# A change to a kernel

A Trainium2 kernel in Tile. Each change is traced through the code before it is run; then its result is given, and at the end why.

## The reference

~~~python
import math
import jax, jax.numpy as jnp
from jax import lax
import numpy as np
D_MODEL = 1024
BATCH = 1
SEQ = 1024
DEPTH = 2
CHUNK = 64
MEM_LEN = 256
N_MIXERS = 2
N_A = (DEPTH + 1) // 2
N_B = DEPTH // 2
D_LRU = D_MODEL // 2
LRU_BLOCKS = 8
LRU_BLK = D_LRU // LRU_BLOCKS
CONV_WIDTH = 4
LRU_C = 8.0
FOX_HEADS = 8
FOX_HD = 64
FOX_WIDTH = FOX_HEADS * FOX_HD
Q_BLOCK = 128
XA_HEADS = 4
XA_HD = 128
XA_WIDTH = XA_HEADS * XA_HD
D_FF = 4 * D_MODEL
EPS = 1e-6
NEG_INF = -1e30
kernel_name = "hybrid_rglru_fox_memxattn_trunk"
def rms_norm(x, g):
    xf = x.astype(jnp.float32)
    y = xf * lax.rsqrt(jnp.mean(xf * xf, axis=-1, keepdims=True) + EPS)
    return (y * g.astype(jnp.float32)).astype(x.dtype)
def _lin_combine(left, right):
    a1, b1 = left
    a2, b2 = right
    return a1 * a2, a2 * b1 + b2
def rglru_group(h, w_in, conv_w, conv_b, w_r, b_r, w_i, b_i, lam):
    B, S, _ = h.shape
    proj = h @ w_in
    u, gate, xq = jnp.split(proj, [D_LRU, 2 * D_LRU], axis=-1)
    u = lax.conv_general_dilated(
        u, conv_w[:, None, :].astype(u.dtype), window_strides=(1,),
        padding=[(CONV_WIDTH - 1, 0)], dimension_numbers=("NWC", "WIO", "NWC"),
        feature_group_count=D_LRU) + conv_b
    ub = u.reshape(B, S, LRU_BLOCKS, LRU_BLK)
    r = jax.nn.sigmoid(jnp.einsum("bsnc,ncd->bsnd", ub, w_r).reshape(B, S, D_LRU) + b_r)
    i = jax.nn.sigmoid(jnp.einsum("bsnc,ncd->bsnd", ub, w_i).reshape(B, S, D_LRU) + b_i)
    log_a = -LRU_C * r.astype(jnp.float32) * jax.nn.softplus(-lam.astype(jnp.float32))
    a = jnp.exp(log_a)
    b = jnp.sqrt(-jnp.expm1(2.0 * log_a)) * (i.astype(jnp.float32) * u.astype(jnp.float32))
    _, hs = lax.associative_scan(_lin_combine, (a, b), axis=1)
    y = hs.astype(h.dtype) * jax.nn.gelu(gate, approximate=True)
    return y, xq
def fox_group(h, w_in, b_f, q_gain, k_gain):
    B, S, _ = h.shape
    n_qb = S // Q_BLOCK
    proj = h @ w_in
    q, k, v, f_logit, xq = jnp.split(
        proj, [FOX_WIDTH, 2 * FOX_WIDTH, 3 * FOX_WIDTH, 3 * FOX_WIDTH + FOX_HEADS], axis=-1)
    q = rms_norm(q.reshape(B, S, FOX_HEADS, FOX_HD), q_gain)
    k = rms_norm(k.reshape(B, S, FOX_HEADS, FOX_HD), k_gain)
    v = v.reshape(B, S, FOX_HEADS, FOX_HD)
    log_f = jax.nn.log_sigmoid(f_logit.astype(jnp.float32) + b_f.astype(jnp.float32))
    c = jnp.cumsum(log_f, axis=1).transpose(0, 2, 1)
    kh = k.transpose(0, 2, 1, 3)
    vh = v.transpose(0, 2, 1, 3)
    q_blocks = q.reshape(B, n_qb, Q_BLOCK, FOX_HEADS, FOX_HD).transpose(1, 0, 3, 2, 4)
    c_blocks = c.reshape(B, FOX_HEADS, n_qb, Q_BLOCK).transpose(2, 0, 1, 3)
    q_pos = jnp.arange(S, dtype=jnp.int32).reshape(n_qb, Q_BLOCK)
    k_pos = jnp.arange(S, dtype=jnp.int32)
    scale = 1.0 / math.sqrt(FOX_HD)
    def one_block(args):
        qb, cb, pos = args
        s = jnp.einsum("bhqd,bhkd->bhqk", qb, kh).astype(jnp.float32) * scale
        s = s + cb[..., :, None] - c[:, :, None, :]
        s = jnp.where(pos[:, None] >= k_pos[None, :], s, NEG_INF)
        p = jax.nn.softmax(s, axis=-1)
        return jnp.einsum("bhqk,bhkd->bhqd", p.astype(vh.dtype), vh)
    o = lax.map(one_block, (q_blocks, c_blocks, q_pos))
    o = o.transpose(1, 0, 3, 2, 4).reshape(B, S, FOX_WIDTH)
    return o, xq
def memory_group(xq, mem, g_mem, w_kv, q_gain, k_gain):
    B, S, _ = xq.shape
    M = mem.shape[1]
    kv = rms_norm(mem, g_mem) @ w_kv
    k, v = jnp.split(kv, [XA_WIDTH], axis=-1)
    q = rms_norm(xq.reshape(B, S, XA_HEADS, XA_HD), q_gain)
    k = rms_norm(k.reshape(B, M, XA_HEADS, XA_HD), k_gain)
    v = v.reshape(B, M, XA_HEADS, XA_HD)
    s = jnp.einsum("bshd,bmhd->bhsm", q, k).astype(jnp.float32) * (1.0 / math.sqrt(XA_HD))
    p = jax.nn.softmax(s, axis=-1)
    o = jnp.einsum("bhsm,bmhd->bshd", p.astype(v.dtype), v)
    return o.reshape(B, S, XA_WIDTH)
def sqrelu_mlp(h, w1, w2):
    return jnp.square(jax.nn.relu(h @ w1)) @ w2
def setup_inputs(seed: int = 0) -> dict:
    key = jax.random.key(seed)
    ks = jax.random.split(key, 32)
    f32 = jnp.float32
    def nrm(k, shape, fan_in):
        return jax.random.normal(k, shape, f32) * (fan_in ** -0.5)
    def gain(k, shape):
        return 1.0 + 0.05 * jax.random.normal(k, shape, f32)
    def small(k, shape):
        return 0.02 * jax.random.normal(k, shape, f32)
    x = jax.random.normal(ks[0], (BATCH, SEQ, D_MODEL), f32)
    mem = jax.random.normal(ks[1], (BATCH, MEM_LEN, D_MODEL), f32)
    a_c = jax.random.uniform(ks[2], (N_A, D_LRU), f32, 0.9, 0.999)
    s_lam = a_c ** (1.0 / LRU_C)
    lru_lambda = jnp.log(s_lam) - jnp.log1p(-s_lam)
    return {
        "x": x,
        "mem": mem,
        "norm_mix": gain(ks[3], (DEPTH, D_MODEL)),
        "norm_mem": gain(ks[4], (DEPTH, D_MODEL)),
        "w_mem_kv": nrm(ks[5], (DEPTH, D_MODEL, 2 * XA_WIDTH), D_MODEL),
        "xa_q_gain": gain(ks[6], (DEPTH, XA_HD)),
        "xa_k_gain": gain(ks[7], (DEPTH, XA_HD)),
        "w_out": nrm(ks[8], (DEPTH, D_LRU + XA_WIDTH, D_MODEL), D_LRU + XA_WIDTH),
        "norm_mlp": gain(ks[9], (DEPTH, D_MODEL)),
        "w_mlp_in": nrm(ks[10], (DEPTH, D_MODEL, D_FF), D_MODEL),
        "w_mlp_out": nrm(ks[11], (DEPTH, D_FF, D_MODEL), D_FF),
        "w_in_a": nrm(ks[12], (N_A, D_MODEL, 2 * D_LRU + XA_WIDTH), D_MODEL),
        "conv_w": nrm(ks[13], (N_A, CONV_WIDTH, D_LRU), CONV_WIDTH),
        "conv_b": small(ks[14], (N_A, D_LRU)),
        "w_rgate": nrm(ks[15], (N_A, LRU_BLOCKS, LRU_BLK, LRU_BLK), LRU_BLK),
        "b_rgate": small(ks[16], (N_A, D_LRU)),
        "w_igate": nrm(ks[17], (N_A, LRU_BLOCKS, LRU_BLK, LRU_BLK), LRU_BLK),
        "b_igate": small(ks[18], (N_A, D_LRU)),
        "lru_lambda": lru_lambda,
        "w_in_b": nrm(ks[19], (N_B, D_MODEL, 3 * FOX_WIDTH + FOX_HEADS + XA_WIDTH), D_MODEL),
        "b_forget": jax.random.uniform(ks[20], (N_B, FOX_HEADS), f32, 1.0, 6.0),
        "fox_q_gain": gain(ks[21], (N_B, FOX_HD)),
        "fox_k_gain": gain(ks[22], (N_B, FOX_HD)),
    }
def reference(x, mem, norm_mix, norm_mem, w_mem_kv, xa_q_gain, xa_k_gain, w_out,
              norm_mlp, w_mlp_in, w_mlp_out, w_in_a, conv_w, conv_b, w_rgate, b_rgate,
              w_igate, b_igate, lru_lambda, w_in_b, b_forget, fox_q_gain, fox_k_gain):
    for layer in range(DEPTH):
        h = rms_norm(x, norm_mix[layer])
        j = layer // N_MIXERS
        if layer % N_MIXERS == 0:
            y_mix, xq = rglru_group(h, w_in_a[j], conv_w[j], conv_b[j], w_rgate[j], b_rgate[j],
                                    w_igate[j], b_igate[j], lru_lambda[j])
        else:
            y_mix, xq = fox_group(h, w_in_b[j], b_forget[j], fox_q_gain[j], fox_k_gain[j])
        y_mem = memory_group(xq, mem, norm_mem[layer], w_mem_kv[layer],
                             xa_q_gain[layer], xa_k_gain[layer])
        x = x + jnp.concatenate([y_mix, y_mem], axis=-1) @ w_out[layer]
        x = x + sqrelu_mlp(rms_norm(x, norm_mlp[layer]), w_mlp_in[layer], w_mlp_out[layer])
    return x
_drawn_inputs = setup_inputs
def setup_inputs(seed=0):
    import zlib
    import numpy as np
    out = dict(_drawn_inputs(seed))
    spreads = {}
    factors = {'norm_mem': 8.0,
     'xa_q_gain': 8.0,
     'xa_k_gain': 8.0,
     'b_rgate': 34.062,
     'b_igate': 29.835,
     'fox_q_gain': 22.446,
     'fox_k_gain': 22.699}
    for name, (base, spread) in spreads.items():
        noise = np.random.default_rng([zlib.crc32(name.encode()), seed]).standard_normal(out[name].shape)
        drawn = base * np.exp(spread * noise) if base else spread * noise
        out[name] = __import__('jax').numpy.asarray(drawn.astype(out[name].dtype))
    for name, factor in factors.items():
        out[name] = (out[name] * factor).astype(out[name].dtype)
    return out
~~~

## The kernel

This version passes the check below. Parts that the changes do not touch are left out, as marked.

~~~python
import math
from collections import deque
from contextlib import ExitStack
import concourse.bass as bass
import concourse.tile as tile
from concourse import mybir
from concourse.masks import make_identity
from concourse._compat import with_exitstack
F32 = mybir.dt.float32
F32R = mybir.dt.float32r
I32 = mybir.dt.int32
AF = mybir.ActivationFunctionType
ALU = mybir.AluOpType
AX = mybir.AxisListType
PSUM = bass.MemoryType.PSUM
DRAM = bass.MemoryType.DRAM
P = 128
S = 1024
D = 1024
H = 512
KD = 8
M = 256
DFF = 4096
EPS = 1e-6
# ... lines 25 to 27 left out
MAGIC = 12582912.0
BIG = 3.0e38
GELU_C = math.sqrt(2.0 / math.pi)
PCOLS = {}
def _layout():
    n = 0
    for name, w in (
        ("gmix0", 8), ("gmix1", 8), ("gmem0", 8), ("gmem1", 8), ("gmlp0", 8), ("gmlp1", 8),
        ("xq0", 1), ("xq1", 1), ("xk0", 1), ("xk1", 1), ("conv", 16), ("convb", 4),
        ("br", 4), ("bi", 4), ("lam", 4), ("fq", 1), ("fk", 1), ("bf", 8),
    ):
        PCOLS[name] = (n, w)
        n += w
    return n
NPAR = _layout()
class Slots:
    def __init__(self, tiles):
        self.free_ = deque(tiles)
        self.low = len(tiles)
    def get(self):
        t = self.free_.popleft()
        self.low = min(self.low, len(self.free_))
        return t
    def put(self, *ts):
        for t in ts:
            self.free_.append(t)
def drain(g):
    for _ in g:
        pass
def advance(g, n=1):
    live = True
    for _ in range(n):
        if next(g, StopIteration) is StopIteration:
            live = False
            break
    return live
def weave(main, side, rate):
    acc = 0.0
    for _ in main:
        acc += rate
        k = int(acc)
        acc -= k
        advance(side, k)
def chain(*gs):
    for g in gs:
        yield from g
PRM = {
    "nz": 4,
    "xorder": 0,
    "in_a0": 0.3, "xq0": 0.7, "in_u1": 1.0,
    "in_g1": 1.0, "xq1": 1.0, "op0": 1.0, "op1": 0.3,
    "fp00": 1.0, "mid": 1.2, "fp10": 0.8, "fp11": 1.0, "opx": 0.8, "opl": 0.5,
    "cp_xa0": 0, "cp_xa1": 0, "cp_xb0": 0, "cp_xb1": 0, "cp_f00": 0, "cp_f01": 0, "cp_f10": 0, "cp_f11": 0,
    "cp_kv0": 0, "cp_kv1": 0,
    "pa": (1, 3), "pb0": (), "pb1": (), "pb2": (), "pm0": (), "pm1": (),
}
class Builder:
    NR = 58
    NF = 25
    FW = 515
    PB = {"pj": 2, "s": 2, "pt": 3, "o": 1}
    def __init__(self, ctx, tc, ins, out):
        self.tc, self.nc, self.ins, self.out = tc, tc.nc, ins, out
        nc = self.nc
        cst = ctx.enter_context(tc.tile_pool(name="cst", bufs=1))
        self.sm = ctx.enter_context(tc.tile_pool(name="sm", bufs=2))
        self.ps = ctx.enter_context(tc.tile_pool(name="ps", bufs=1, space=PSUM))
        self.dr = ctx.enter_context(tc.tile_pool(name="dr", bufs=1, space=DRAM))
        self.cst = cst
        self.R = Slots([cst.tile([P, 512], F32R, name=f"r{i}") for i in range(self.NR)])
        self.F = Slots([cst.tile([P, self.FW], F32, name=f"f{i}") for i in range(self.NF)])
        self.wraw = [cst.tile([P, 1056], F32, name=f"wr{i}") for i in range(2)]
        self.whi = [cst.tile([P, 1056], F32R, name=f"wh{i}") for i in range(3)]
        self.wlo = [cst.tile([P, 1056], F32R, name=f"wl{i}") for i in range(3)]
        self.par = cst.tile([P, NPAR], F32, name="par")
        nc.sync.dma_start(self.par, ins["par"])
        self.ident = cst.tile([P, P], F32, name="ident")
        make_identity(nc, self.ident)
        self.ones = cst.tile([P, P], F32, name="ones")
        nc.vector.memset(self.ones, 1.0)
        self.cD = cst.tile([P, 1], F32, name="cD")
        nc.vector.memset(self.cD, 1.0 / D)
        self.grp = None
        self.grp_prev, self.grp_cur = [], []
        self.plan = []
        self.wpos = self.wload = self.wrawn = 0
        self.rs_tok = [None, None]
# ... lines 115 to 117 left out
        self.uid = 0
        self.pool_parts = PRM["pa"]
        self.done = set()
        self.hid = {}
# ... lines 122 to 127 left out
    def nm(self, s):
        self.uid += 1
        return f"{s}_{self.uid}"
    def pc(self, name, i=0, n=1):
        a = PCOLS[name][0] + i
        return self.par[:, a:a + n]
    def psum(self, tag):
        return self.ps.tile([P, 512], F32, tag=tag, bufs=self.PB[tag], name=self.nm("ps" + tag))
    def small(self, n, tag, bufs=2):
        return self.sm.tile([P, n], F32, tag=tag, bufs=bufs, name=self.nm(tag))
    def after(self, later, earlier):
        self.tc.add_manual_dep(
            later.ins, earlier.ins.name,
            mybir.DependencyInfo(mybir.DependencyClass.NoSync, mybir.DependencyReason.DATA),
            reason="order")
    def tab(self, grp, *a, **k):
        i = self.nc.scalar.activation(*a, **k)
        if grp != self.grp:
            self.grp = grp
            self.grp_prev, self.grp_cur = self.grp_cur, []
            for p in self.grp_prev:
                self.after(i, p)
        else:
            self.after(i, self.grp_cur[0])
        self.grp_cur.append(i)
        return i
    def _wbuf(self, i, bufs):
        return bufs[i % len(bufs)][:, :self.plan[i][1]]
    def _wraw(self, upto):
        while self.wrawn < min(len(self.plan), upto):
            i = self.wrawn
            self.nc.sync.dma_start(self._wbuf(i, self.wraw), self.plan[i][0])
            self.wrawn += 1
    def _wsplit(self, upto):
        nc = self.nc
        while self.wload < min(len(self.plan), upto):
            i = self.wload
            self._wraw(i + 1)
            n = self.plan[i][1]
            parts = self.plan[i][2]
            raw, hi, lo = (self._wbuf(i, b) for b in (self.wraw, self.whi, self.wlo))
            for q in range(parts):
                s = slice(q * n // parts, (q + 1) * n // parts)
                nc.scalar.activation(hi[:, s], raw[:, s], AF.Copy)
                eng = nc.gpsimd if q in self.pool_parts else nc.vector
                eng.tensor_tensor(lo[:, s], raw[:, s], hi[:, s].bitcast(F32), ALU.subtract)
            self.wload += 1
            self._wraw(self.wload + 2)
    def wnext(self):
        i = self.wpos
        self.wpos += 1
        self._wsplit(i + 3)
        return self._wbuf(i, self.whi), self._wbuf(i, self.wlo)
    def wpair(self):
        i = self.wpos
        self.wpos += 2
        self._wsplit(i + 3)
        return [(self._wbuf(j, self.whi), self._wbuf(j, self.wlo)) for j in (i, i + 1)]
    def mm(self, out, terms):
        n = len(terms)
        for j, (a, b) in enumerate(terms):
            self.nc.tensor.matmul(out, lhsT=a, rhs=b, start=(j == 0), stop=(j == n - 1))
    def mmq(self, out, terms, q):
        n = len(terms)
        for j, (a, b) in enumerate(terms):
            self.nc.tensor.matmul(out, lhsT=a, rhs=b, start=(j == 0), stop=(j == n - 1))
            if (j + 1) % q == 0 and j + 1 < n:
                yield
    @staticmethod
    def t3(ah, al, bh, bl):
        return [(ah, bh), (ah, bl), (al, bh)]
    def rsqrt(self, v, n, tag):
        nc = self.nc
        y = self.small(n, tag)
        t = self.small(n, tag + "t")
        nc.vector.tensor_scalar(y.bitcast(I32), v.bitcast(I32), -0.5, float(0x5F3759DF), ALU.mult, ALU.add)
        for _ in range(3):
            nc.vector.tensor_tensor(t, y, y, ALU.mult)
            nc.vector.scalar_tensor_tensor(t, t, -0.5, v, ALU.mult, ALU.mult)
            nc.vector.scalar_tensor_tensor(y, t, 1.5, y, ALU.add, ALU.mult)
        return y
    def log1p_exp_negabs(self, z, n, tag):
        nc = self.nc
        V = nc.vector
# ... lines 212 to 237 left out
    def sqacc(self, k, h, xt, eng=None):
        nc = self.nc
        sq = self.F.get()
        nc.scalar.activation(sq[:, :H], xt, AF.Square)
        if k == 0:
            self.ss[h] = sq
        else:
            (eng or nc.gpsimd).tensor_tensor(self.ss[h][:, :H], self.ss[h][:, :H], sq[:, :H], ALU.add)
            self.F.put(sq)
    def split(self, xt, g, n=H):
        hi, lo = self.R.get(), self.R.get()
        self.nc.scalar.activation(hi[:, :n], xt, AF.Copy, scale=g)
        self.nc.vector.scalar_tensor_tensor(lo[:, :n], xt, g, hi[:, :n].bitcast(F32), ALU.mult, ALU.subtract)
        return hi, lo
    def split_sb(self, src, n=H):
        hi, lo = self.R.get(), self.R.get()
        self.nc.scalar.activation(hi[:, :n], src, AF.Copy)
        self.nc.vector.tensor_tensor(lo[:, :n], src, hi[:, :n].bitcast(F32), ALU.subtract)
        return hi, lo
    def norm_fin(self, h, bcast):
        drain(self.norm_fin_g(h, bcast))
    def norm_fin_g(self, h, bcast):
        nc = self.nc
        ss = self.ss[h]
        st = self.psum("o")
        for t in range(4):
            self.mm(st[:, t:t + 1], [(ss[:, t * P:(t + 1) * P], self.cD)])
        self.vx[h] = self.small(4, f"vx{h}")
        nc.vector.tensor_scalar(self.vx[h], st[:, :4], EPS, None, ALU.add)
        self.rs_tok[h] = self.rsqrt(self.vx[h], 4, f"rst{h}")
        self.F.put(ss)
        if bcast:
            yield
            dg = self.F.get()
            for t in range(4):
                nc.vector.tensor_scalar(dg[:, t * P:(t + 1) * P], self.ident, self.rs_tok[h][:, t:t + 1], None, ALU.mult)
            pb = self.psum("o")
            self.mm(pb, [(self.ones, dg[:, :H])])
            self.rsb[h] = dg
            nc.scalar.activation(dg[:, :H], pb, AF.Copy)
    def load_x(self, k, h, src):
        x = self.F.get()
        self.nc.sync.dma_start(x[:, :H], src[k, :, h * H:(h + 1) * H])
        return x
    def norm_split(self, h, g, src, stats):
        xs = self.xg[h] = []
        for k in range(8):
            x = self.load_x(k, h, src)
            if stats:
                self.sqacc(k, h, x[:, :H])
            xs.append(self.split(x[:, :H], self.pc(g, k)))
            self.F.put(x)
            yield
    def xg_free(self, h):
        for hi, lo in self.xg[h]:
            self.R.put(hi, lo)
    def tok_proj(self, xs, t, ws, n):
        ps = self.psum("pj")
        c = slice(t * P, (t + 1) * P)
        terms = []
        for k in range(8):
            wh, wl = ws[k // 4]
            s = slice((k % 4) * n, (k % 4 + 1) * n)
            terms += self.t3(xs[k][0][:, c], xs[k][1][:, c], wh[:, s], wl[:, s])
        yield from self.mmq(ps[:, :n], terms, 12)
        return ps
    def raw_stats(self, ps, raw, st, hd, dve):
        nc = self.nc
        if dve:
            nc.vector.tensor_copy(raw, ps[:, :M])
        else:
            nc.scalar.activation(raw, ps[:, :M], AF.Copy)
        sq = self.F.get()
        nc.scalar.activation(sq[:, :M], raw, AF.Square)
        nc.vector.reduce_sum(st, sq[:, :M].rearrange("p (a b) -> p a b", b=hd), AX.X)
        self.F.put(sq)
    def plan_kv(self, l, idx=range(8)):
        for c in idx:
            self.plan.append((self.ins["wkv"][l * 8 + c], 1024, 4))
    def kv(self, l):
        nc = self.nc
# ... lines 319 to 324 left out
        for i in range(4):
            a, b = self.R.get(), self.R.get()
            rel += [a, b]
            for j in range(2):
# ... lines 329 to 332 left out
                xs.append((a[:, s], b[:, s]))
            sq = ss if i == 0 else self.F.get()
            nc.scalar.activation(sq[:, :H], raw[i][:, :H], AF.Square)
            if i:
                nc.gpsimd.tensor_tensor(ss[:, :H], ss[:, :H], sq[:, :H], ALU.add)
                self.F.put(sq)
        self.F.put(*raw)
# ... lines 340 to 345 left out
        for c in range(2):
            ws = self.wpair()
            for t in range(2):
                ps = yield from self.tok_proj(xs, t, ws, M)
                self.raw_stats(ps, kn[t][:, c * M:(c + 1) * M], kst[:, t * 4 + c * 2:t * 4 + c * 2 + 2], P, PRM[f"cp_kv{l}"])
                yield
        st = self.psum("o")
# ... lines 353 to 364 left out
        for t in range(2):
            v3 = kn[t][:, :H].rearrange("p (a b) -> p a b", b=P)
            nc.vector.tensor_tensor(v3, v3, rk[:, t * 4:(t + 1) * 4].unsqueeze(2).broadcast_to([P, 4, P]), ALU.mult)
        self.vM = [(self.R.get(), self.R.get()) for _ in range(2)]
        for c in range(2):
# ... lines 370 to 383 left out
            kt = self.R.get()
            nc.scalar.activation(kt[:, :M], pt[:, :M], AF.Copy, scale=gkq)
            nc.vector.scalar_tensor_tensor(kt[:, M:], pt[:, :M], gkq, kt[:, :M].bitcast(F32), ALU.mult, ALU.subtract)
            self.kT.append(kt)
        self.F.put(*kn)
    def kv_free(self):
        self.R.put(*self.kT)
        for a, b in self.vM:
            self.R.put(a, b)
    def xq_proj(self, h, l=0):
        nc = self.nc
        raw = [self.F.get() for _ in range(4)]
        st = self.small(16, "xst", 1)
        for c in range(2):
            ws = self.wpair()
            for t in range(4):
                ps = yield from self.tok_proj(self.xg[h], t, ws, M)
                self.raw_stats(ps, raw[t][:, c * M:(c + 1) * M], st[:, t * 4 + c * 2:t * 4 + c * 2 + 2], P, PRM[f"cp_x{'ab'[l]}{h}"])
                yield
        ve = self.small(4, "fve", 1)
        nc.vector.tensor_scalar(ve, self.vx[h], EPS, None, ALU.mult)
        for t in range(4):
            s4 = st[:, t * 4:(t + 1) * 4]
            nc.vector.tensor_scalar(s4, s4, 1.0 / 128, ve[:, t:t + 1], ALU.mult, ALU.add)
        r = self.rsqrt(st, 16, "xr")
        for t in range(4):
            v3 = raw[t][:, :H].rearrange("p (a b) -> p a b", b=P)
            nc.gpsimd.tensor_tensor(v3, v3, r[:, t * 4:(t + 1) * 4].unsqueeze(2).broadcast_to([P, 4, P]), ALU.mult)
        self.xraw = raw
    def xattn(self, h):
        nc = self.nc
        raw = self.xraw
        xqs = []
        for hd in range(4):
            pt = self.psum("pt")
            for t in range(4):
                nc.tensor.transpose(pt[:, t * P:(t + 1) * P], raw[t][:, hd * P:(hd + 1) * P], self.ident)
            xqs.append(self.split_sb(pt))
            yield
        self.F.put(*raw)
        pts = [[], []]
        def scores(pr):
            for t in range(4):
                sp = self.psum("s")
                for j in range(2):
                    qh, ql = xqs[2 * pr + j]
                    kt = self.kT[2 * pr + j]
                    c = slice(t * P, (t + 1) * P)
                    self.mm(sp[:, j * M:(j + 1) * M], self.t3(qh[:, c], ql[:, c], kt[:, :M], kt[:, M:]))
                nb = self.small(2, "xnb")
                nc.vector.reduce_max(nb, sp.rearrange("p (a b) -> p a b", b=M), AX.X)
                nc.vector.tensor_scalar(nb, nb, -1.0, None, ALU.mult)
                p = self.F.get()
                sm = self.small(2, "xsm")
                for j in range(2):
# ... lines 439 to 442 left out
                for j in range(2):
                    nc.gpsimd.tensor_scalar(p[:, j * M:(j + 1) * M], p[:, j * M:(j + 1) * M], rc[:, j:j + 1], 0.0, ALU.mult, ALU.add)
                pts[pr].append(p)
                yield
# ... lines 447 to 449 left out
        def values(pr):
            pend = None
            o = None
            def pv(hd, mt, ph, pl, o):
                vh, vl = self.vM[mt]
                c = slice(hd * P, (hd + 1) * P)
                for q, (a, b) in enumerate(self.t3(vh[:, c], vl[:, c], ph, pl)):
                    nc.tensor.matmul(o, lhsT=a, rhs=b, start=(mt == 0 and q == 0), stop=(mt == 1 and q == 2))
                self.R.put(ph, pl)
                if mt == 1:
                    ys.append(self.split_sb(o))
            for j in range(2):
                hd = 2 * pr + j
                for mt in range(2):
# ... lines 464 to 466 left out
                    ph, pl = self.split_sb(pt)
                    if pend is not None:
                        pv(*pend)
                    if mt == 0:
# ... lines 471 to 477 left out
        a, b = scores(1), values(0)
        live = True
        while live:
            x1, x2 = advance(a), advance(b)
            live = x1 or x2
            yield
        yield from values(1)
    def plan_st(self, name, idx):
        for i in idx:
            self.plan.append((self.ins[name][i], 1024, 1))
    def plan_mv(self, name, idx=range(4)):
        for i in idx:
            self.plan.append((self.ins[name][i], 1024, 4))
    def proj_T(self, xs, tag="pj"):
        wh, wl = self.wnext()
        ps = self.psum(tag)
        terms = []
        for k in range(8):
            c = slice(k * P, (k + 1) * P)
            terms += self.t3(wh[:, c], wl[:, c], xs[k][0], xs[k][1])
        yield from self.mmq(ps, terms, 6)
        return ps
    def lru_init(self):
        nc = self.nc
        self.halo = [self.cst.tile([P, 3], F32, name=f"halo{m}") for m in range(4)]
        self.hsl = [self.cst.tile([P, 1], F32, name=f"hsl{m}") for m in range(4)]
        for m in range(4):
            nc.vector.memset(self.halo[m], 0.0)
    def lru_setup(self):
        nc = self.nc
        lam = self.pc("lam", 0, 4)
        L = self.log1p_exp_negabs(lam, 4, "spl")
# ... lines 510 to 512 left out
        self.sp4 = self.cst.tile([P, 4], F32, name="sp4")
        self.sp8 = self.cst.tile([P, 4], F32, name="sp8")
# ... lines 515 to 549 left out
    def lru_gate(self, h, m, ps):
        nc = self.nc
        g, t = self.F.get(), self.F.get()
        G, T = g[:, :H], t[:, :H]
        nc.vector.tensor_tensor(G, ps, self.rsb[h][:, :H], ALU.mult)
        nc.scalar.activation(T, G, AF.Square)
        nc.gpsimd.tensor_scalar(T, T, 0.044715, 1.0, ALU.mult, ALU.add)
        nc.gpsimd.tensor_tensor(T, T, G, ALU.mult)
        self.tab("e", T, T, AF.Tanh, scale=GELU_C)
        nc.vector.scalar_tensor_tensor(G, T, 1.0, G, ALU.add, ALU.mult)
        self.F.put(t)
        return g
    def lru_scan(self, h, ri):
        nc = self.nc
        V = nc.vector
# ... lines 565 to 574 left out
        for m in range(4):
# ... lines 576 to 580 left out
            V.tensor_scalar(t[:, n], t[:, n], -1.0, 2.0, ALU.mult, ALU.add)
            nc.gpsimd.tensor_tensor(r0[:, n], r0[:, n], t[:, n], ALU.mult)
            self.F.put(t)
            self.tab("q", r[:, n], r[:, n], AF.Sqrt, scale=4.0)
            yield
        ys = []
        for m in range(4):
            r, i = ri[m]
            inv = r0s[m]
            nc.gpsimd.tensor_tensor(r[:, n], r[:, n], inv[:, n], ALU.mult)
            V.tensor_tensor(i[:, n], i[:, n], r[:, n], ALU.mult)
            V.tensor_scalar(inv[:, n], inv[:, n], 2.0, -1.0, ALU.mult, ALU.add)
            V.tensor_tensor_scan(r[:, n], inv[:, n], i[:, n], 0.0 if h == 0 else self.hsl[m], ALU.mult, ALU.add)
            if h == 0:
                V.tensor_copy(self.hsl[m], r[:, 511:512])
# ... lines 596 to 599 left out
    def lru_out(self, h, gts):
        self.ymix[h] = []
        n = slice(0, H)
        for g, r in zip(gts, self.hs[h]):
            self.nc.vector.scalar_tensor_tensor(g[:, n], g[:, n], 0.5, r[:, n], ALU.mult, ALU.mult)
            self.ymix[h].append(self.split_sb(g[:, n]))
            self.F.put(g, r)
            yield
    def outproj(self, h, ks, src, dst, gain, last):
        nc = self.nc
        if last and gain is not None:
            self.xg[h] = []
            self.x[h] = []
        for m in range(8):
# ... lines 614 to 617 left out
            for i, k in enumerate(ks):
                c = slice(i * P, (i + 1) * P)
                terms += self.t3(wh[:, c], wl[:, c], *(self.ymix[h][k] if k < 4 else self.ymem[h][k - 4]))
            yield from self.mmq(ps, terms, 6)
            xv = x[:, :H]
            nc.vector.tensor_tensor(xv, xv, ps, ALU.add)
            if last:
                self.sqacc(m, h, xv, None if gain is None else nc.vector)
            if dst is not None:
                nc.sync.dma_start(dst[m, :, h * H:(h + 1) * H], xv)
            if last and gain is not None:
                self.xg[h].append(self.split(xv, self.pc(gain, m)))
                self.x[h].append(x)
            else:
                self.F.put(x)
            yield
        for k in ks:
            self.R.put(*(self.ymix[h][k] if k < 4 else self.ymem[h][k - 4]))
    def outproj2(self, h, k0, k1, src, gain, side):
        nc = self.nc
# ... lines 638 to 640 left out
        def terms(ks, ws):
            t = []
            for i, k in enumerate(ks):
                c = slice(i * P, (i + 1) * P)
                t += self.t3(ws[0][:, c], ws[1][:, c], *(self.ymix[h][k] if k < 4 else self.ymem[h][k - 4]))
            return t
        def part(ps, ks, first, last):
            ts = terms(ks, self.wnext())
            for j, (a, b) in enumerate(ts):
                nc.tensor.matmul(ps, lhsT=a, rhs=b, start=(first and j == 0), stop=(last and j == len(ts) - 1))
                if j == 5:
                    yield
        for m in range(n):
            pss.append(self.psum(tags[m]))
            yield from part(pss[m], k0, True, False)
            advance(side, 2)
            yield
        drain(side)
        self.xg[h] = []
        self.x[h] = []
        for m in range(8):
            x = self.load_x(m, h, src)
            if m == n:
                pss.append(self.psum("pj"))
                yield from part(pss[m], k0, True, False)
            yield from part(pss[m], k1, False, True)
            xv = x[:, :H]
            nc.vector.tensor_tensor(xv, xv, pss[m], ALU.add)
            self.sqacc(m, h, xv, nc.vector)
            self.xg[h].append(self.split(xv, self.pc(gain, m)))
            self.x[h].append(x)
            yield
        for k in k0 + k1:
            self.R.put(*(self.ymix[h][k] if k < 4 else self.ymem[h][k - 4]))
    def kv_gw_free(self):
        self.kv_free()
        for a, b in self.gw:
            self.R.put(a, b)
        yield
    def plan_mlp(self, l):
        w1 = [(self.ins["w1"][l * 32 + m], 1024, 1) for m in range(32)]
        w2 = [(self.ins["w2"][l * 32 + i], 1024, 1) for i in range(32)]
        self.plan += w1[0:4]
        for g in range(8):
            self.plan += w1[4 * (g + 1):4 * (g + 1) + 2]
            self.plan += w2[4 * g:4 * g + 4]
            self.plan += w1[4 * (g + 1) + 2:4 * (g + 2)]
    def mlp_z(self, m, hs, hook=None):
        nc = self.nc
        wh, wl = self.wnext()
        for h in hs:
            xs = self.xg[h]
            ps = self.psum("pj")
            terms = []
            for k in range(8):
                c = slice(k * P, (k + 1) * P)
                terms += self.t3(wh[:, c], wl[:, c], xs[k][0], xs[k][1])
            yield from self.mmq(ps, terms, 6)
            if hook is not None and h == 1:
                hook()
            r = self.F.get()
            n = slice(0, H)
            nc.vector.scalar_tensor_tensor(r[:, n], ps, 0.0, self.rsb[h][:, n], ALU.max, ALU.mult)
            hi, lo = self.R.get(), self.R.get()
            nc.scalar.activation(hi, r[:, n], AF.Square)
            nc.gpsimd.tensor_tensor(r[:, n], r[:, n], r[:, n], ALU.mult)
            nc.vector.tensor_tensor(lo, r[:, n], hi.bitcast(F32), ALU.subtract)
            self.F.put(r)
            self.hid[(m, h)] = (hi, lo)
            yield
    def mlp_early(self, nz):
        for m in range(nz):
            yield from self.mlp_z(m, (0,))
    def mlp(self, l, src, nz, nxt=None):
        nc = self.nc
        hid = self.hid
        for m in range(4):
            drain(self.mlp_z(m, (1,) if m < nz else (0, 1), (lambda: self.norm_fin(1, True)) if m == 0 else None))
        self.x[0] = [self.load_x(k, 0, src) for k in range(8)]
        for g in range(8):
            if g < 7:
                for m in range(4 * g + 4, 4 * g + 6):
                    drain(self.mlp_z(m, (0, 1)))
            else:
                for h in range(2):
                    self.xg_free(h)
                    self.F.put(self.rsb[h])
                if l == 0:
                    advance(nxt)
                    self.xg[0] = []
            for c in range(4):
                wh, wl = self.wnext()
                for d in range(2):
                    dm = 2 * c + d
                    for h in range(2):
                        ps = self.psum("pj")
                        terms = []
                        for kk in range(4):
                            s = slice(kk * M + d * P, kk * M + (d + 1) * P)
                            terms += self.t3(wh[:, s], wl[:, s], *hid[(4 * g + kk, h)])
                        self.mm(ps, terms)
                        x = self.x[h][dm][:, :H]
                        nc.vector.tensor_tensor(x, x, ps, ALU.add)
                        if g == 7:
                            if l == 0:
                                nc.sync.dma_start(self.xs[dm, :, h * H:(h + 1) * H], x)
                                self.sqacc(dm, h, x, nc.vector if h == 0 else None)
                                if h == 0:
                                    self.xg[0].append(self.split(x, self.pc("gmix1", dm)))
                            else:
                                nc.sync.dma_start(self.out[dm, :, h * H:(h + 1) * H], x)
                            self.F.put(self.x[h][dm])
            for m in range(4 * g, 4 * g + 4):
                for h in range(2):
                    self.R.put(*hid[(m, h)])
            if g < 7:
                for m in range(4 * g + 6, 4 * g + 8):
                    drain(self.mlp_z(m, (0, 1)))
    def fox_setup(self):
        nc = self.nc
        self.tri = self.cst.tile([P, P], F32, name="tri")
        nc.gpsimd.memset(self.tri, 1.0)
        nc.gpsimd.affine_select(out=self.tri, in_=self.tri, pattern=[[1, P]], base=0,
                                channel_multiplier=-1, compare_op=ALU.is_ge, fill=0.0)
        self.idr = self.cst.tile([P, P], F32R, name="idr")
        nc.scalar.activation(self.idr, self.ident, AF.Copy)
        self.msk = self.cst.tile([P, P], F32R, name="msk")
        t = self.F.get()
        nc.gpsimd.memset(t[:, :P], 0.0)
        nc.gpsimd.affine_select(out=t[:, :P], in_=t[:, :P], pattern=[[-1, P]], base=0,
                                channel_multiplier=1, compare_op=ALU.is_ge, fill=1.0e30)
        nc.scalar.activation(self.msk, t[:, :P], AF.Copy)
        self.F.put(t)
        self.gk8 = self.cst.tile([P, 1], F32, name="gk8")
        nc.vector.tensor_scalar(self.gk8, self.pc("fk"), -0.125, None, ALU.mult)
        self.cs = self.dr.tile([2, 32, P], F32, name="cscr")
        self.kscr = self.dr.tile([2, 8, 2, 64, H], F32, name="kscr")
        self.qscr = self.dr.tile([2, 8, 2, 64, H], F32, name="qscr")
        self.yscr = self.dr.tile([4, P, H], F32, name="yscr")
        self.carry = None
    def plan_fox(self, c):
        for w in ("wkb", "wqb"):
            self.plan_mv(w, (2 * c, 2 * c + 1))
        for kk in range(2):
            self.plan.append((self.ins[f"wvb{c}"][kk], 1024 if c else 1056, 4))
    def fox_proj(self, h, c):
        nc = self.nc
        xs = self.xg[h]
        rs = self.rs_tok[h]
        raw = [self.F.get() for _ in range(4)]
        st = self.small(32, "fst", 1)
        for w in range(2):
            ws = self.wpair()
            for t in range(4):
                ps = yield from self.tok_proj(xs, t, ws, M)
                self.raw_stats(ps, raw[t][:, w * M:(w + 1) * M], st[:, t * 8 + w * 4:t * 8 + w * 4 + 4], 64, PRM[f"cp_f{h}{c}"])
                yield
        ve = self.small(4, "fve", 1)
        nc.vector.tensor_scalar(ve, self.vx[h], EPS, None, ALU.mult)
        for t in range(4):
            s8 = st[:, t * 8:(t + 1) * 8]
            nc.vector.tensor_scalar(s8, s8, 1.0 / 64, ve[:, t:t + 1], ALU.mult, ALU.add)
        r = self.rsqrt(st, 32, "fr")
        for t in range(4):
            v3 = raw[t][:, :H].rearrange("p (a b) -> p a b", b=64)
            nc.vector.tensor_tensor(v3, v3, r[:, t * 8:(t + 1) * 8].unsqueeze(2).broadcast_to([P, 8, 64]), ALU.mult)
        def trans(i):
            pt = self.psum("pt")
            for t in range(4):
                nc.tensor.transpose(pt[:, t * P:(t + 1) * P], raw[t][:, i * P:(i + 1) * P], self.ident)
            hi, lo = self.split(pt, self.gk8 if i < 2 else self.pc("fq"))
            scr = self.kscr if i < 2 else self.qscr
            hd = 4 * c + 2 * (i % 2)
            for j, x in enumerate((hi, lo)):
                nc.sync.dma_start(scr[h, hd:hd + 2, j], x.bitcast(F32))
            self.R.put(hi, lo)
        if c == 0:
            fl = self.small(32, "fl", 1)
            fl3 = fl.rearrange("p (a t) -> p a t", t=4)
        ws = self.wpair()
        n = 256 if c else 264
        for t in range(4):
            ps = yield from self.tok_proj(xs, t, ws, n)
            v = self.R.get()
            v4 = v.rearrange("p (a b) -> p a b", b=P)
            src = ps[:, :M].rearrange("p (a b) -> p a b", b=64)
            nc.scalar.activation(v4[:, :, 0:64], src, AF.Copy, scale=rs[:, t:t + 1])
            nc.vector.scalar_tensor_tensor(v4[:, :, 64:128], src, rs[:, t:t + 1],
                                           v4[:, :, 0:64].bitcast(F32), ALU.mult, ALU.subtract)
            self.vst[(4 * h + t, c)] = v
            if c == 0:
                nc.vector.scalar_tensor_tensor(fl3[:, :, t], ps[:, 256:264], rs[:, t:t + 1],
                                               self.pc("bf", 0, 8), ALU.mult, ALU.add)
# ... lines 834 to 839 left out
    def fox_decay(self, h, fl):
        nc = self.nc
        L = self.log1p_exp_negabs(fl, 32, "lf")
# ... lines 843 to 852 left out
        if h == 0:
            nc.vector.memset(pre3[:, :, 0], 0.0)
        else:
            nc.vector.tensor_copy(pre3[:, :, 0], self.carry)
        for t in range(4):
# ... lines 858 to 865 left out
        ct = self.sm.tile([32, P], F32, tag="ct", bufs=1, name=self.nm("ct"))
# ... lines 867 to 869 left out
    def fox_load(self, h, hd):
        nc = self.nc
        qs = []
        for j in range(2):
            q = self.R.get()
            nc.gpsimd.dma_start(q, self.qscr[h, hd, j:j + 1].broadcast_to([2, 64, H]))
            qs.append(q)
        ks = []
        for b in range(h + 1):
            k = self.R.get()
            nc.gpsimd.dma_start(k, self.kscr[b, hd].rearrange("a p t -> (a p) t"))
            ks.append(k)
        return qs, ks
    def fox_ck(self, h, hd):
        ck = []
        for b in range(h + 1):
            c = self.F.get()
            self.nc.sync.dma_start(c[:, :H], self.cs[b, hd * 4:(hd + 1) * 4].rearrange("a b -> (a b)").unsqueeze(0).broadcast_to([P, H]))
            ck.append(c)
        return ck
    def fox_scores(self, h, hd, qk, ps):
# ... lines 891 to 893 left out
        for i in range(4):
            row, mn = [], None
            for b in range(h + 1):
                n = H if b < h else (i + 1) * P
                sp = self.psum("s")
                c = slice(i * P, (i + 1) * P)
                for a, q in enumerate(qs):
                    nc.tensor.matmul(sp[:, :n], lhsT=q[:, c], rhs=ks[b][:, :n], start=(a == 0), stop=(a == 1 and b < h))
                if b == h:
                    nc.tensor.matmul(sp[:, i * P:n], lhsT=self.idr, rhs=self.msk, start=False, stop=True)
                s = self.F.get()
                m2 = self.small(1, f"mn{b}", 3)
                nc.vector.tensor_tensor_reduce(s[:, :n], sp[:, :n], ck[b][:, :n], 1.0,
                                               BIG if mn is None else mn, ALU.add, ALU.min, accum_out=m2)
                mn = m2
                row.append((s, n))
# ... lines 910 to 916 left out
            for s, n in row:
                nc.gpsimd.tensor_scalar(s[:, :n], s[:, :n], rc, 0.0, ALU.mult, ALU.add)
            ps.append([s for s, _ in row])
            yield
        self.R.put(*qs, *ks)
        self.F.put(*ck)
    def fox_pv(self, h, hd, ps):
# ... lines 924 to 926 left out
        def pv(j, c, ph, pl):
            v = self.vst[(j, hd // 4)][:, (hd % 4) * P:(hd % 4 + 1) * P]
            nc.tensor.matmul(o[:, c], lhsT=v, rhs=ph[:, c], start=(j == 0), stop=False)
            nc.tensor.matmul(o[:, c], lhsT=v, rhs=pl[:, c], start=False, stop=(j == nj - 1))
            self.R.put(ph, pl)
        pend = None
        for j in range(nj):
            b, jj = j // 4, j % 4
            lo_i = jj if b == h else 0
            pt = self.psum("pt")
            for i in range(lo_i, 4):
# ... lines 938 to 942 left out
            if jj == 3:
                self.F.put(*[row[b] for row in ps])
            if pend is not None:
                pv(*pend)
            pend = (j, c, ph, pl)
# ... lines 948 to 951 left out
        n = slice(0, H)
        a, b = (slice(0, 64), slice(64, 128)) if hd % 2 == 0 else (slice(64, 128), slice(0, 64))
        nc.scalar.activation(self.osum[a, n], o[b, :], AF.Copy)
        nc.vector.tensor_tensor(self.osum[a, n], self.osum[a, n], o[a, :], ALU.add)
        if hd % 2:
            if h == 0:
                nc.sync.dma_start(self.yscr[hd // 2], self.osum[:, n])
            else:
                self.ymix[h].append(self.split_sb(self.osum[:, n]))
            self.F.put(self.osum)
        yield
    def fox(self, h):
# ... lines 964 to 966 left out
        for hd in range(9):
            while hd < 8 and (h, hd // 4) not in self.done:
                yield
            if hd < 8:
                ps = []
                if qk is None:
                    qk = self.fox_load(h, hd)
                sc = self.fox_scores(h, hd, qk, ps)
                qk = None
            else:
                sc = iter(())
            pv = self.fox_pv(h, hd - 1, pend) if hd else iter(())
            live = True
            rows = 0
            while live:
                live = advance(sc)
                rows += 1
                for _ in range(1 + h):
                    live = advance(pv) or live
                yield
            pend = ps
    def run(self):
        self.xs = self.dr.tile([8, P, S], F32, name="xspill")
        nc = self.nc
        xT = self.ins["xT"]
        K_M, K_X, K_0, K_1 = [4, 5, 6, 7], [0, 1, 2, 3], [0, 1], [2, 3]
        self.plan_st("wina", range(4))
        for m in range(4):
            self.plan_kv(0, (2 * m, 2 * m + 1))
            self.plan_st("wina", (4 + m,))
        self.plan_mv("wxqa")
        self.plan_mv("wxqa")
        self.plan_st("wina", range(8))
        self.plan_st("wout0", range(8))
        w0 = self.ins["wout0"]
        self.plan += [(w0[m, :, 0:512], 512, 1) for m in range(7)]
        self.plan += [(w0[m, :, 512:1024], 512, 1) for m in range(7)]
        self.plan += [(w0[7, :, 0:512], 512, 1), (w0[7, :, 512:1024], 512, 1)]
        self.plan_mlp(0)
        self.plan_kv(1)
        self.plan_mv("wxqb")
        self.plan_fox(0)
        self.plan_fox(1)
        self.plan += [(self.ins["wout1m"][m], 512, 1) for m in range(8)]
        self.plan_mv("wxqb")
        self.plan_fox(0)
        self.plan_fox(1)
        self.plan += [(self.ins["wout1x"][m], 512, 1) for m in range(8)]
        self.plan += [(self.ins["wout1m"][m], 512, 1) for m in range(8)]
        self.plan += [(self.ins["w1"][32 + m], 1024, 1) for m in range(PRM["nz"])]
        self.plan += [(self.ins["wout1x"][m], 512, 1) for m in range(8)]
        self.plan_mlp(1)
        self._wraw(1)
        nrm = [self.norm_split(h, "gmix0", xT, True) for h in range(2)]
        advance(nrm[0], 4)
        self._wraw(2)
        drain(nrm[0])
        kv = self.kv(0)
        gts = [[], []]
        ris = [{}, {}]
        def in_a0():
            ucs = {}
            h = 0
            nf = self.norm_fin_g(h, True)
            ps = []
            self.lru_init()
            for m in range(4):
                ps.append((yield from self.proj_T(self.xg[h], "pj" if m < 2 else "s")))
                if m < 2:
                    advance(nf)
                    yield
                if m == 1:
                    for j in range(2):
                        ucs[j] = self.lru_u(h, j, ps[j])
                    self.lru_setup()
                    advance(kv)
                elif m > 1:
                    ucs[m] = self.lru_u(h, m, ps[m])
                    yield
            for m in range(3):
                ris[h][m] = self.lru_gates(h, m, ucs[m])
            for m in range(4):
                for _ in range(4):
                    advance(kv)
                    yield
                ps = yield from self.proj_T(self.xg[h])
# ... lines 1053 to 1056 left out
            self.F.put(self.rsb[h])
            drain(kv)
        ucs1 = {}
        def in_u1():
            for m in range(4):
                ps = yield from self.proj_T(self.xg[1])
                ucs1[m] = self.lru_u(1, m, ps)
                yield
        def in_g1():
            for m in range(4):
                ps = yield from self.proj_T(self.xg[1])
                gts[1].append(self.lru_gate(1, m, ps))
                yield
            self.F.put(self.rsb[1])
        side = nrm[1]
        weave(in_a0(), side, PRM["in_a0"])
        drain(side)
        lru0 = chain(self.lru_scan(0, ris[0]), self.lru_out(0, gts[0]))
        weave(self.xq_proj(0), lru0, PRM["xq0"])
        drain(lru0)
        self.xg_free(0)
        self.norm_fin(1, True)
        xa0 = self.xattn(0)
        weave(self.xq_proj(1), xa0, PRM["xq1"])
        weave(in_u1(), xa0, PRM["in_u1"])
        drain(xa0)
        for m in range(4):
            ris[1][m] = self.lru_gates(1, m, ucs1[m])
        side = [self.xattn(1), self.lru_scan(1, ris[1])]
        side = chain(*side[::-1 if PRM["xorder"] else 1])
        weave(in_g1(), side, PRM["in_g1"])
        self.xg_free(1)
        side = chain(side, self.lru_out(1, gts[1]))
        weave(self.outproj(0, K_M + K_X, xT, self.xs, None, True), side, PRM["op0"])
        side = chain(side, self.kv_gw_free())
        ns = self.norm_split(0, "gmlp0", self.xs, False)
        self.norm_fin(0, True)
        weave(self.outproj2(1, K_M, K_X, xT, "gmlp0", side), ns, PRM["op1"])
        drain(ns)
        kv = self.kv(1)
        self.pool_parts = PRM["pm0"]
        self.mlp(0, self.xs, 0, kv)
        self.fox_setup()
        self.norm_fin(0, False)
        drain(kv)
        self.vst = {}
        drain(self.xq_proj(0, 1))
        self.norm_fin(1, False)
        xa = self.xattn(0)
        self.pool_parts = PRM["pb0"]
        weave(self.fox_proj(0, 0), xa, PRM["fp00"])
        drain(xa)
        fx = self.fox(0)
        opm = self.outproj(0, K_M, self.xs, self.xs, None, False)
        drain(self.fox_proj(0, 1))
        self.xg_free(0)
        weave(chain(opm, self.norm_split(1, "gmix1", self.xs, False), self.xq_proj(1, 1)), fx, PRM["mid"])
        drain(fx)
        xa = self.xattn(1)
        self.pool_parts = PRM["pb1"]
# ... lines 1117 to 1128 left out
        def early():
            yield from self.outproj(0, K_X, self.xs, self.xs, None, True)
            self.norm_fin(0, True)
            ns = self.norm_split(0, "gmlp1", self.xs, False)
            op = self.outproj(1, K_M, self.xs, self.xs, None, False)
            for k, _ in enumerate(op):
                if k % 4 == 3:
                    advance(ns)
                yield
            drain(ns)
            yield from self.mlp_early(NZ)
        NZ = PRM["nz"]
# ... lines 1141 to 1148 left out
def kernel_body(ctx: ExitStack, tc: tile.TileContext, ins, out):
    Builder(ctx, tc, ins, out).run()
def _pack(inp):
    import numpy as np
    f = {k: np.ascontiguousarray(np.asarray(v)) for k, v in inp.items()}
    C = np.ascontiguousarray
    def st(w):
        k, n = w.shape
        return C(w.reshape(k // P, P, n // P, P).transpose(2, 1, 0, 3).reshape(n // P, P, k))
    def mv(w, width=256, kc=4):
        k, n = w.shape
        return C(w.reshape(k // (P * kc), kc, P, n // width, width).transpose(3, 0, 2, 1, 4)
                 .reshape(-1, P, kc * width))
# ... lines 1162 to 1173 left out
    w0, w1 = (f["w_out"][l].reshape(8, P, D) for l in range(2))
# ... lines 1175 to 1191 left out
    def put(name, a):
        s, w = PCOLS[name]
        par[:, s:s + w] = a
    def cols(v):
        return v.reshape(-1, P).T
# ... lines 1197 to 1207 left out
    put("fq", np.tile(f["fox_q_gain"][0], 2)[:, None])
    put("fk", np.tile(f["fox_k_gain"][0], 2)[:, None])
# ... lines 1210 to 1212 left out
def kernel(**inputs):
# ... lines 1214 to 1219 left out
    for name, a in arrays.items():
        feed[f"in_{name}_dram"] = a
        args[name] = nc.dram_tensor(f"in_{name}_dram", a.shape, mybir.dt.from_np(a.dtype), kind="ExternalInput").ap()
    out = nc.dram_tensor("out_0_dram", (8, P, S), F32, kind="ExternalOutput").ap()
# ... lines 1224 to 1229 left out
~~~

## The check

Each version is built for the chip and then run in the instruction-level simulator with its race detector on. The run must end, and the outputs must be finite and agree with the reference within bounds. A version can fail by a data race, a semaphore race, a deadlock, NaN or inf, wrong values, a read of memory that it has not written, or a refusal by the build. The simulator fills memory that was never written with NaN and refuses most reads of bytes that still belong to an earlier tile. Tile gives a tile its slot at its first write; tiles of one tag take their slots in the order in which the code first writes them, while other ready work may be reordered; a deadlock over slots is found when the kernel is built.

## Change 1, to the kernel above

~~~diff
--- before.py
+++ after.py
@@ -677,10 +677,10 @@
         for a, b in self.gw:
             self.R.put(a, b)
         yield
-    def plan_mlp(self, l):
+    def plan_mlp(self, l, nz):
         w1 = [(self.ins["w1"][l * 32 + m], 1024, 1) for m in range(32)]
         w2 = [(self.ins["w2"][l * 32 + i], 1024, 1) for i in range(32)]
-        self.plan += w1[0:4]
+        self.plan += w1[nz:4] + (w1[0:4] if nz else [])
         for g in range(8):
             self.plan += w1[4 * (g + 1):4 * (g + 1) + 2]
             self.plan += w2[4 * g:4 * g + 4]
@@ -696,7 +696,7 @@
                 c = slice(k * P, (k + 1) * P)
                 terms += self.t3(wh[:, c], wl[:, c], xs[k][0], xs[k][1])
             yield from self.mmq(ps, terms, 6)
-            if hook is not None and h == 1:
+            if hook is not None:
                 hook()
             r = self.F.get()
             n = slice(0, H)
@@ -714,8 +714,16 @@
     def mlp(self, l, src, nz, nxt=None):
         nc = self.nc
         hid = self.hid
-        for m in range(4):
-            drain(self.mlp_z(m, (1,) if m < nz else (0, 1), (lambda: self.norm_fin(1, True)) if m == 0 else None))
+        nf = self.norm_fin_g(1, True)
+        step = lambda: advance(nf)
+        if nz:
+            for m in range(nz, 4):
+                drain(self.mlp_z(m, (0,), step))
+            for m in range(4):
+                drain(self.mlp_z(m, (1,), step))
+        else:
+            for m in range(4):
+                drain(self.mlp_z(m, (0, 1), step))
         self.x[0] = [self.load_x(k, 0, src) for k in range(8)]
         for g in range(8):
             if g < 7:
@@ -1002,7 +1010,7 @@
         self.plan += [(w0[m, :, 0:512], 512, 1) for m in range(7)]
         self.plan += [(w0[m, :, 512:1024], 512, 1) for m in range(7)]
         self.plan += [(w0[7, :, 0:512], 512, 1), (w0[7, :, 512:1024], 512, 1)]
-        self.plan_mlp(0)
+        self.plan_mlp(0, 0)
         self.plan_kv(1)
         self.plan_mv("wxqb")
         self.plan_fox(0)
@@ -1015,7 +1023,7 @@
         self.plan += [(self.ins["wout1m"][m], 512, 1) for m in range(8)]
         self.plan += [(self.ins["w1"][32 + m], 1024, 1) for m in range(PRM["nz"])]
         self.plan += [(self.ins["wout1x"][m], 512, 1) for m in range(8)]
-        self.plan_mlp(1)
+        self.plan_mlp(1, PRM["nz"])
         self._wraw(1)
         nrm = [self.norm_split(h, "gmix0", xT, True) for h in range(2)]
         advance(nrm[0], 4)
~~~

### Trace

1. The diff, hunk by hunk.
- `plan_mlp(self, l, nz)`: the leading entry becomes `w1[nz:4] + (w1[0:4] if nz else [])`. It touches the order of weights through `wraw`, `whi` and `wlo`.
- `mlp_z`: the hook condition loses `h == 1`. The hook now runs once per (m, h), after `mmq` and before `r = self.F.get()`.
- `mlp`: `norm_fin(1, True)`, drained whole at m = 0, becomes a generator `nf = self.norm_fin_g(1, True)` with `step` advancing it once per call. The first four blocks get two loop forms, by `nz`. It touches `ss[1]`, `vx[1]`, `rs_tok[1]`, `rsb[1]`, PSUM tag "o", and F and R slots.
- `run`: `plan_mlp(0, 0)` and `plan_mlp(1, PRM["nz"])`.

2. Weight order. For layer 0, nz = 0: `w1[0:4]` plus an empty list, four entries, as before. For layer 1, `PRM["nz"]` is 4: `w1[4:4]` is empty, then `w1[0:4]`, again the same four. Consumers: at nz = 0, m = 0..3 each call `wnext` once. At nz = 4, `for m in range(nz, 4)` has no trip, and the second loop calls `wnext` four times for m = 0..3 with h = 1. Four entries meet four calls. The four earlier entries `self.ins["w1"][32 + m]` remain for `mlp_early(NZ)`. The stream of weights is therefore unchanged, and `_wsplit` sees the same indices.

3. What one `step` does. `norm_fin_g` issues the four statistics matmuls into an "o" tile, writes `vx[1]`, calls `rsqrt` into `rs_tok[1]` and returns `ss` to F. With `bcast` true it then meets `yield`. Only the next advance gets `dg`, fills it with four diagonal blocks, multiplies by `ones`, executes `self.rsb[h] = dg` and copies the PSUM tile into `dg`. `advance(g, n=1)` performs exactly one `next`. So two `step` calls are needed before `self.rsb[1]` names the new tile; a third and later call meets an exhausted generator and returns harmlessly.

4. Layer 0, `self.mlp(0, self.xs, 0, kv)`, first trip: m = 0, h = 0. After its 24 matmuls the hook runs: step one, statistics only. Then `self.rsb[0]` is read; it was set by `self.norm_fin(0, True)` before `outproj2`. Next m = 0, h = 1: matmuls, hook, step two, `rsb[1] = dg`. The following line
`nc.vector.scalar_tensor_tensor(r[:, n], ps, 0.0, self.rsb[h][:, n], ALU.max, ALU.mult)`
reads `rsb[1]` after the ScalarE copy into `dg`, a dependency Tile records. m = 1, 2, 3 find the generator finished. Layer 0 is whole.

5. PSUM and slots in layer 0. The "o" tag has one buffer; `st` is read by the VectorE `tensor_scalar` before `pb` is first written, and Tile orders the reuse. Between the two steps `mlp_z` takes and returns `r` in F and takes one (hi, lo) pair in R that the old order took as well. The `ss` slot is returned one block earlier, which only eases F. This closes without a shortage.

6. Layer 1. The `mlp(1, ...)` call sits in omitted lines, but `NZ = PRM["nz"]` and `yield from self.mlp_early(NZ)` are printed. `mlp_early` has already made `hid[(m, 0)]` for m = 0..3, and the plan holds just one further set of those four blocks for the h = 1 half, so the nz = 4 branch is the one that fits the printed plan. First loop: `range(4, 4)`, no trip, so no `step` is spent there. Second loop, m = 0, h = 1: matmuls of block 0 with `xg[1]`, then the hook: step one. The generator stops at `yield`. `rsb[1]` is not reassigned.

7. Which tile does `self.rsb[1]` name at that read? Could something set it earlier in layer 1? The printed layer-1 calls are `self.norm_fin(1, False)`, which skips the `if bcast` body, and `self.norm_fin(0, True)` in `early`, which sets index 0 only. Had the omitted tail already drained `norm_fin(1, True)`, the old hook would have returned `ss[1]` to F a second time. So the name still refers to layer 0's `dg`, which the g = 7 branch of layer 0's MLP returned by `self.F.put(self.rsb[h])`. That F tile has gone back through the deque of 25 and served `fox_proj` and `fox_scores`.

8. Following the read. The operand is legal: an SBUF F tile of 515 columns, sliced to 512, beside one PSUM input. F tiles are fixed tiles of pool `cst`, so the slot is never handed to another Tile tile; the recycling is done in Python by `Slots`. The bytes were written, at the least by the layer 0 broadcast. Tile orders this read against the last writers of that tile. Nothing is unwritten or unordered; even if `r` happens to be the same tile, the operation is elementwise in place.

9. Its effect. For m = 0, h = 1, `r` becomes max(ps, 0) times leftover contents in place of the per-token reciprocal RMS. `hi` is its square and `lo` the remainder, stored in `hid[(0, 1)]`. At g = 0 the w2 matmuls with kk = 0 add that block into all eight `x[1][dm]`. So 128 of the 4096 hidden features are scaled by unrelated numbers for tokens 512 to 1023.

10. The remaining trips: m = 1, h = 1 makes step two, sets `rsb[1]`, and is right, as are m = 2 and 3. `self.F.put(self.rsb[h])` at g = 7 returns the new tile once. No slot is lost or doubled, and no wait lacks a producer.

11. Could the leftovers give inf instead? The mask value 1e30 passes through `fox_scores` tiles, but the rows are later rescaled as probabilities by `rc`; the lines between are omitted. Nothing printed forces an overflow, since ordinary leftovers are activations, squares or probabilities.

12. Weighing. The plan, PSUM use and layer 0 all hold. The one fault is met on every schedule, because the order of Python calls fixes it: one `step` before a read that needs two. The build and run are expected to end with finite but wrong outputs for the second half of the sequence; NaN or inf is a small remainder.

Verdict before the run: it gives wrong values (chance of passing: 4 in 100).

### Result

The version gave wrong values.

~~~text
output 0 (1, 1024, 1024): relative error 5.242e+04 (under 2e-2 is asked for); farthest at (0, 786, 684): -11911451.0 for 5.478987693786621
~~~

## Trying a fix

Steps 6 to 9 found this fault. The kernel's -11911451.0 against 5.478987693786621 stands at token 786, inside 512 to 1023, the half that `rsb[1]` scales. When `nz` is 4, a second `step` must precede the first h = 1 read; issuing the statistics ahead of that loop keeps the split.

~~~diff
--- before.py
+++ after.py
@@ -720,4 +720,5 @@
             for m in range(nz, 4):
                 drain(self.mlp_z(m, (0,), step))
+            step()
             for m in range(4):
                 drain(self.mlp_z(m, (1,), step))
~~~

With `nz` at 4, the added `step()` makes the statistics and the hook of m = 0 makes the broadcast, so `rsb[1]` is new before its read. `ss[1]` returns to F earlier, and no F tile is taken in between; the "o" tile keeps its order. Layer 0 is untouched. The remaining risk is the left-out call of `mlp` for layer 1, if `ss[1]` were not complete there, which is unlikely since the old hook used it too. Chance of passing: 95 in 100.

The patched version passed the check.

The pass confirms the cure on the path with `nz` at 4: both halves of `norm_fin_g` now precede the first h = 1 read, and the split survives. It gives up the old place of the statistics, whose matmuls now stand before those of block 0 in the code. Values of 1 to 3 were not tried, and the patched version was not run on a chip. The layer 1 call of `mlp` is left out, but layer 0 passes 0 and the added line runs only under `if nz:`, so the changed result shows that the layer 1 call takes that branch.

## Why change 1 failed

The rule comes from the code: a generator body past a `yield` has not run, so a name that it assigns keeps its old object until the `next` that passes that point. Before the change, `norm_fin(1, True)` drained the generator whole inside the first h = 1 hook, which protected the read. The instructions themselves name the wrong tile, so a chip would compute wrong values too (not run).

The trace in hindsight. Steps 6 and 7 decided it: the empty first loop leaves one `next` before a read that needs two, and the name stays on the old tile. They inferred the layer 1 call and the absence of another assignment, since those lines are left out; both results fit that. Step 7's list of the printed layer 1 calls is incomplete: it omits `self.norm_fin(0, False)`, which assigns no `rsb` and so leaves its conclusion standing. Step 11 left inf open, and the first result settles it with a finite wrong value. The pass of the patched version shows no second fault on the path that was run.

To carry over. When a drained generator becomes one advanced step by step, count the `next` calls made before the first read of each name it assigns, on every branch including those whose earlier loop is empty.
